# A change to a kernel

A Trainium2 kernel in raw Bass. Each change is traced through the code before it is run; then its result is given, and at the end why.

## The inputs

From the reference program:

~~~python
D_MODEL = 1024
BATCH = 1
SEQ = 256
DEPTH = 4
N_MIXERS = 3
HEAD_DIM = 64
N_HEADS = 12
MIX_WIDTH = N_HEADS * HEAD_DIM
N_MEM = 256
N_MEM_HEADS = 4
MEM_WIDTH = N_MEM_HEADS * HEAD_DIM
ROPE_DIM = HEAD_DIM // 4
ROPE_THETA = 500000.0
POS_OFFSET_RANGE = 8192
IDX_HEADS = 8
IDX_DIM = 64
TOPK_MAX = 256
QBLOCK_A = 64
DIL_PAIRS = ((128, 1), (512, 4), (2048, 16))
B_GROUP_HEADS = 4
B_V_DIM = MIX_WIDTH // B_GROUP_HEADS
MOBA_BLOCK = 256
MOBA_TOPK = 3
QBLOCK_C = 16
D_FF = -(-8 * D_MODEL // (3 * 256)) * 256
ALPHA = (2 * DEPTH) ** 0.25
BETA = (8 * DEPTH) ** -0.25
LN_EPS = 1e-5
WIDTH_A = 3 * MIX_WIDTH + IDX_HEADS * IDX_DIM + IDX_HEADS + IDX_DIM + MEM_WIDTH
WIDTH_BC = 3 * MIX_WIDTH + MEM_WIDTH
DEPTH_2 = 2
RW_HEADS = 8
RW_HEAD = 64
RW_DIM = RW_HEADS * RW_HEAD
RW_LORA_W = 64
RW_LORA_A = 64
RW_LORA_G = 128
RW_SPLITS = [RW_DIM, 2 * RW_DIM, 3 * RW_DIM, 3 * RW_DIM + RW_LORA_W,
             3 * RW_DIM + RW_LORA_W + RW_LORA_A]
SG_GROUPS = 4
SG_CHUNK = 128
def setup_inputs(seed=0):
    out = dict(first_inputs(seed))
    for name, value in second_inputs(seed + 1).items():
        if name != "x":
            out[name + "_2"] = value
    return out
def setup_inputs(seed=0):
    import zlib
    import numpy as np
    out = dict(_drawn_inputs(seed))
    spreads = {}
    factors = {'mem_ln_g': 8.0,
     'mem_ln_b': 5.239,
     'idx_kn_g': 6.04,
     'idx_kn_b': 8.0,
     'rw_w2_2': 8.0,
     'rw_a0_2': 2.786,
     'rw_k_k_2': 6.945,
     'rw_k_a_2': 4.851,
     'rw_gn_g_2': 8.0,
     'rw_gn_b_2': 8.0,
     'sg_ln_g_2': 8.0,
     'sg_ln_b_2': 8.0,
     'mla_q_norm_2': 8.0,
     'mla_kv_norm_2': 8.0,
     'moe_b_group_2': 8.0,
     'moe_b_expert_2': 8.0}
    for name, (base, spread) in spreads.items():
        noise = np.random.default_rng([zlib.crc32(name.encode()), seed]).standard_normal(out[name].shape)
        drawn = base * np.exp(spread * noise) if base else spread * noise
        out[name] = jnp.asarray(drawn.astype(out[name].dtype))
    for name, factor in factors.items():
        out[name] = (out[name] * factor).astype(out[name].dtype)
    return out
~~~

## The kernel

This version passes the check below. Parts that the changes do not touch are left out, as marked.

~~~python
import math
from contextlib import ExitStack, contextmanager
import numpy as np
import concourse.bass as bass
from concourse import mybir
ALU = mybir.AluOpType
ACT = mybir.ActivationFunctionType
AX = mybir.AxisListType
F32 = mybir.dt.float32
I32 = mybir.dt.int32
U32 = mybir.dt.uint32
P = 128
D = 1024
SEQ = 256
NT = SEQ // P
KD = D // P
# ... lines 17 to 34 left out
ALPHA_2 = (2 * DEPTH_2) ** 0.25
# ... lines 36 to 40 left out
AB_IN = RW_SHIFT + 1024
MLA_HEADS = 16
# ... lines 43 to 48 stand in the diff
TOGETHER = 4
ROUNDS = EXPERTS // TOGETHER
PIECES = 6 * TOGETHER
PLACES = P // TOGETHER
COLUMNS = EXPERTS
RING = 12
# ... lines 55 to 71 stand in the diff
    behind = [oldest[(count + n) % RING] for n in range(RING)]
    elsewhere = [s for s in cycle if s not in oldest][:rest - whole]
    last = behind[:rest - whole - len(elsewhere)] + elsewhere
    places = once + cycle * (whole // len(cycle)) + last
    taken, earlier = {}, []
    for m, s in enumerate(places):
        earlier.append(taken.get(s))
# ... lines 79 to 83 left out
FFN_HELD = 6
# ... lines 85 to 92 left out
FIRST_CHUNKS = (((2304, 512), (2816, 328), (0, 512), (512, 512), (1024, 512), (1536, 512), (2048, 256)), BC_CHUNKS, BC_CHUNKS)
# ... lines 94 to 110 left out
    lo = ROUTER_CONST + CONST_AT[name][0] - CONST_AT["numbers"][0]
    return slice(lo, lo + CONST_AT[name][1])
def mixer_const(name):
    lo = CONST_AT[name][0] - CONST_AT["rw_masks"][0]
# ... lines 115 to 118 left out
        at, n = CONST_AT[name]
# ... lines 120 to 145 left out
    put("places", np.tile(np.arange(PLACES), (P, 1)))
# ... lines 147 to 150 left out
class Tally:
    def __init__(self, sem, ahead=0):
        self.sem = sem
        self.n = -ahead
        self.turn = None
    def skip(self, k=1):
        self.n += k
    def next(self, k=1):
        self.n += k
        return self.value()
    def due(self):
        self.n += 1
        return self.turn is not None or self.n > 0
    def value(self):
        if self.turn is None:
            return self.n
        i, per = self.turn
        assert self.n > 0
        return i * per + self.n
@contextmanager
def rounds(eng, count, per):
    first = {t: t.n for t in per}
# ... lines 173 to 182 left out
def build(nc, A, out):
    ctx = ExitStack()
    with ctx:
        def sem(name):
            return ctx.enter_context(nc.semaphore(name))
        def psum(name, banks):
            return ctx.enter_context(nc.psum_tensor(name, [P, banks, 512], F32))
        ring = ctx.enter_context(nc.sbuf_tensor("ring", [P, RING, SLOT], F32))
# ... lines 191 to 200 left out
        def at(offset, *dims):
            n = math.prod(dims)
            assert offset + n <= ARENA, (offset, dims)
            v = arena[:, offset:offset + n]
            if len(dims) == 1:
                return v
            names = "abcde"[:len(dims)]
            return v.rearrange(f"p ({' '.join(names)}) -> p {' '.join(names)}",
                               **dict(zip(names, dims)))
        xT = at(0, KD, SEQ)
        mixT = at(2048, KD, SEQ)
        memT = at(4096, KD, SEQ)
        PROJ = 6144
# ... lines 214 to 235 left out
        x_sums = at(2048, 4, 4, P)
# ... lines 237 to 245 left out
        out_first, out_third = [spare_flat[:, 3072 + 512 * n:3584 + 512 * n] for n in range(2)]
        unit_silu = out_first.rearrange("p (i f) -> p i f", i=4)
        out_common, out_second = [at(PROJ + 6144 + 512 * n, 512) for n in range(2)]
# ... lines 249 to 255 left out
        def row_sums(kind):
            if kind == LATENT:
                more = late_row_sums.rearrange("p a b n -> p (a b) n")
                places = [mla_row_sums[:, n, :] for n in range(8)] + [more[:, n, :] for n in range(4)]
# ... lines 260 to 272 left out
        GATE = PROJ
# ... lines 274 to 286 left out
        places = at(GATE + 640, TOGETHER, PLACES)
        PAIR = GATE + 768
# ... lines 289 to 298 left out
        EXTRA = PAIR + 4352 + NT * D
# ... lines 300 to 324 left out
        rw_SA = at(5632, 2, 256)
        wmT = at(2048, SG_GROUPS, P)
        loraT = at(2560, NT, 2, P)
        sg_square = at(3072, 512)
        mla_first, mla_third = [at(PROJ + 3072 + 512 * n, 512) for n in range(2)]
        mla_v = at(PROJ, NT, MLA_HEADS * 64)
        mlaT = at(PROJ + 2048, 25, SEQ)
        mla_p = at(ATT, NT, MLA_IN)
        mla_qpe = at(ATT + 1088, NT, MLA_HEADS, 2, 32)
        mla_tmp = at(ATT + 3200, 4, 256)
        mla_kpe = at(ATT + 4224, NT, 4, 32)
        rope2 = at(ATT + 4480, 64)
        mla_qr = at(ATT + 4608, NT, MLA_HEADS * 32)
        latentT = at(2304, 4, SEQ)
# ... lines 339 to 344 stand in the diff
        root_in, root_out, root_power = roots[:, 0:2, :], roots[:, 2:4, :], roots[:, 4, :]
# ... lines 346 to 360 left out
        lin = psum("lin", 4)
        trp = psum("trp", 2)
        sco = psum("sco", 2)
        slot_full = [sem(f"slot_full{s}") for s in range(COLUMNS_PLACE + 1)]
        slots_used = sem("slots_used")
        x_loaded, second_tile_loaded, input_loaded = sem("x_loaded"), sem("second_tile_loaded"), sem("input_loaded")
        proj_done = sem("proj_done")
        tr_full, tr_done = sem("tr_full"), sem("tr_done")
        ln_done = sem("ln_done")
        y_taken = sem("y_taken")
        rope_done = sem("rope_done")
        logit_full = sem("logit_full")
# ... lines 373 to 383 left out
        tokens_summed, weights_summed = sem("tokens_summed"), sem("weights_summed")
# ... lines 385 to 390 stand in the diff
        first_half_loaded = sem("first_half_loaded")
# ... lines 392 to 418 left out
        dve_step = sem("dve_step")
# ... lines 420 to 451 left out
        def product_banks(u):
# ... lines 453 to 456 left out
            both = lambda bank: bank.rearrange("p (i j f) -> p i j f", i=2, f=P)
            return both(a), both(b)[:, 0, :, :], both(c), both(d)
        out_banks = {1: trp[:, 0, :], 6: trp[:, 1, :], 5: sco[:, 0, :], 2: lin[:, 0, :], 3: lin[:, 1, :], 7: lin[:, 2, :], 4: lin[:, 3, :]}
        def quarters(v):
            k, n = v.shape[1], v.shape[2]
            return [[v[:, a * k // 2:(a + 1) * k // 2, b * n // 2:(b + 1) * n // 2] for b in range(2)] for a in range(2)]
# ... lines 463 to 468 stand in the diff
        def _(sp):
            free = Tally(slots_used, ahead=RING)
            place = [0]
            def slot():
                if free.due():
                    sp.wait_ge(slots_used, free.value())
                s = place[0] % RING
                place[0] += 1
                return s
            def load(s, lo, hi, src):
# ... lines 479 to 481 left out
                sp.dma_start(dst, src).then_inc(slot_full[s], 16)
            def load_chunk(w, c, n, per=4):
                K = w.shape[0]
# ... lines 485 to 528 left out
            def load_moe(layer):
# ... lines 530 to 546 left out
                before = place[0]
# ... lines 548 to 556 left out
                for m, src in enumerate(sources()):
                    s = slots[m]
                    if earlier[m] is not None:
                        sp.wait_ge(slots_used, before + earlier[m] + 1)
                    elif s < RING:
                        sp.wait_ge(slots_used, before + (s - before) % RING - RING + 1)
                    elif s == X_PLACE:
                        sp.wait_ge(x_ordered, layer + 1)
# ... lines 565 to 570 stand in the diff
                        sp.wait_ge(logit_full, XA_HEADS * (layer + 1))
                    elif s == VALUES_PLACE and layer:
                        sp.wait_ge(pv_full, 2 * XA_HEADS * (layer + 1))
                    dst = slot_rows(s).rearrange("p (k n) -> p k n", k=src.shape[1])
                    if m < len(slots) - TOGETHER:
                        sp.dma_start(dst, src).then_inc(slot_full[s], 16)
                    else:
                        sp.dma_start(dst[:, :, 0:512], src[:, :, 0:512]).then_inc(first_half_loaded, 16)
                        last_halves.append((s, dst[:, :, 512:D], src[:, :, 512:D]))
                for s, dst, src in last_halves:
                    sp.dma_start(dst, src).then_inc(slot_full[s], 16)
                free.skip(len(slots))
                place[0] += len(slots)
                sp.wait_ge(overflow_known, layer + 1)
                overflow = sp.value_load(ints[0:1, 16 + layer:17 + layer], min_val=0, max_val=1)
                t_added = Tally(rest_added[layer])
                with sp.If(overflow):
                    sp.wait_ge(slots_used, place[0])
                    with rounds(sp, EXPERTS, {t_added: 1}) as i:
                        sp.wait_ge(rest_added[layer], t_added.next())
# ... lines 591 to 689 left out
            for n, (t, lo, hi) in enumerate(((1, 0, D), (0, 0, 512), (0, 512, D))):
                sp.wait_ge(ln_done, NT * (LAYER_NORMS - 1) + n + 1)
                sp.dma_start(out[0, t * P:(t + 1) * P, lo:hi], x[:, t, lo:hi]).then_inc(out_written, 16)
            sp.wait_ge(out_written, 16 * 3)
        @block.tensor
        def _(pe):
            full = [Tally(s) for s in slot_full]
            place = [0]
            t_proj = Tally(proj_done, ahead=2)
            t_tr = Tally(tr_done, ahead=2)
            t_ln = Tally(ln_done)
            t_rope = Tally(rope_done)
            t_exp = Tally(exp_done, ahead=2)
            t_p, t_pt = Tally(p_done), Tally(pt_done)
            t_pv = Tally(pv_done, ahead=4)
# ... lines 705 to 710 stand in the diff
            t_rows_made, t_heads_made = Tally(rows_made), Tally(heads_made)
            t_selected, t_out = Tally(selected), Tally(pair_out)
            t_gm = Tally(gm_done, ahead=2)
            t_vec, t_act = Tally(vec_for_pe), Tally(act_for_pe)
            tr_items = [0]
            lin_items = [0]
            pairs_done = [0]
            def slot(loads=1):
                s = place[0] % RING
                place[0] += 1
                pe.wait_ge(slot_full[s], full[s].next(16 * loads))
                return s
# ... lines 723 to 725 left out
            def mm(o, lhsT, rhs, start=True, stop=True, one_group=True):
                return nc.tensor.matmul(o, lhsT, rhs, start=start, stop=stop, skip_group_check=not one_group)
# ... lines 728 to 748 left out
            def output_products(kind, stored, behind_first, xT_free, loads=(1, 1, 1, 1), free_slots=0, bank_read=None):
                rows = []
                sums, heads = row_sums(kind), head_sums(kind)
                slots = []
                projection_slots.append((slots, stored, xT_free))
                def part(u, n):
                    (w11, third), (w21, w22) = quarters(rows[u])
                    h11, h12, h21, h22 = head_quarters(kind, u)
                    first, second, fourth = sums[u]
                    stationary = {1: h11, 2: h12, 3: heads[u][:, 2, :], 4: h22, 5: heads[u][:, 0, :], 6: heads[u][:, 1, :], 7: h21}[n]
                    moving = {1: w11[:, 0, :], 2: w21[:, 0, :], 3: w22[:, 0, :], 4: fourth, 5: first, 6: second, 7: third[:, 0, :]}[n]
# ... lines 760 to 850 left out
            def linear(srcT, K, N, fresh=False):
                for c, n in chunks_of(N):
                    linear_chunk(srcT, K, n, None, fresh and c == 0)
# ... lines 854 to 890 left out
            def x_columns(t, free_slots=0):
                pe.wait_ge(ln_done, t_ln.next())
                for b in range(0, KD, 4):
                    transposes([x[:, t, (b + j) * P:(b + j + 1) * P] for j in range(4)], free_slots if b == 0 else 0)
            def await_transposes(but=0):
                pe.wait_ge(tr_done, tr_items[0] - but)
# ... lines 897 to 1028 left out
            def ffn(second_tile=None):
                tokens = [[xT[:, 4 * k:4 * k + 4, t * P:(t + 1) * P] for k in range(2)] for t in range(NT)]
                weights = {}
                summed = t_tokens.n
# ... lines 1033 to 1035 left out
                def factors(u, n, j):
                    (w11, third), (w21, w22) = quarters(weights[u][j])
                    first, second, fourth = [weight_sums[:, u % 2, j, i, :, :] for i in range(3)]
                    return {1: (w11, tokens[0][0]), 2: (w21, tokens[0][1]), 3: (w22, x_sums[:, 3, :, :]), 4: (fourth, tokens[1][1]),
                            5: (first, x_sums[:, 0, :, :]), 6: (second, x_sums[:, 1, :, :]), 7: (third, x_sums[:, 2, :, :])}[n]
                def product(u, n):
                    a, b, c, d = product_banks(u)
                    o = {1: a[:, 0, :, :], 2: a[:, 1, :, :], 6: b, 5: c[:, 0, :, :], 7: c[:, 1, :, :], 3: d[:, 0, :, :], 4: d[:, 1, :, :]}[n]
                    for j in range(2):
                        w, moving = factors(u, n, j)
                        for k in range(4):
                            last = mm(o[:, j, :], w[:, k, :], moving[:, k, :], start=k == 0, stop=k == 3)
                        if n == 3:
                            last.then_inc(slots_used, 1)
                    return last
# ... lines 1051 to 1090 left out
                def part(u, n):
                    (w11, third), (w21, w22) = quarters(rows[u])
                    h12, h21, h22, h11 = [hidden[:, u, i, :] for i in range(4)]
                    first, second, fourth = [hidden_sums[:, u, i, :] for i in range(3)]
                    stationary = {1: h11, 2: h12, 3: fourth, 4: h22, 5: first, 6: second, 7: h21}[n]
                    moving = {1: w11[:, 0, :], 2: w21[:, 0, :], 3: w22[:, 0, :], 4: kept_sums[:, u % FFN_HELD, :], 5: late_sums[:, u % 3, 0, :],
# ... lines 1097 to 1119 left out
                for u in held:
                    if u == held[-2]:
# ... lines 1122 to 1149 stand in the diff
                        pe.wait_ge(proj_done, t_proj.value())
                    lin_items[0] += 1
                    if not w:
                        w += [ring[:, slot(), 0:per * n].rearrange("p (k n) -> p k n", k=per) for _ in range(KD // per)]
                    for k in range(KD):
                        last = mm(lin[:, t, 0:n], xT[:, k, t * P:(t + 1) * P], w[k // per][:, k % per, :], start=k == 0, stop=k == KD - 1)
# ... lines 1156 to 1213 left out
                parts = [slice(64 * e, 64 * e + 64) for e in range(2)]
# ... lines 1215 to 1365 left out
            def mla():
# ... lines 1367 to 1401 left out
                await_transposes()
# ... lines 1403 to 1416 left out
                await_transposes()
                pairs = []
                for b in range(MLA_HEADS // 2):
                    both = [slice(64 * e, 64 * e + 64) for e in range(2)]
                    pairs.append(([[(mlaT[r, b, :], mlaT[r, 8 + b, :]), (mlaT[r, 17 + b, :], mlaT[r, 16, :])] for r in both],
                                  [[mla_v[:, k, 64 * (2 * b + e):64 * (2 * b + e) + 64] for k in range(NT)] for e in range(2)], True))
# ... lines 1423 to 1432 stand in the diff
                    even_lin()
# ... lines 1434 to 1447 stand in the diff
                        cross_turn(h + n)
                    if h == 0:
                        pe.wait_ge(proj_done, t_proj.n + 2)
# ... lines 1451 to 1483 left out
            def moe(layer):
# ... lines 1485 to 1518 left out
                slots, _ = expert_slots(place[0], layer)
# ... lines 1520 to 1539 left out
                def expert_parts(k):
                    parts = []
# ... lines 1542 to 1822 left out
            for layer in range(SECOND_LAYERS):
# ... lines 1824 to 1839 left out
                if layer + 1 < SECOND_LAYERS:
# ... lines 1841 to 1844 left out
                    x_columns(0)
                    x_columns(1, 1)
# ... lines 1847 to 1849 left out
        def _(act):
            used = Tally(slots_used)
# ... lines 1852 to 1857 stand in the diff
            lin_items = [0]
            proj_items = [0]
            pairs_done = [0]
            def even_lin():
                lin_items[0] += lin_items[0] % 2
            def evacuate_linear(K, N, dst):
                evacuate_chunks(K, chunks_of(N), dst)
            def evacuate_chunks(K, chunks, dst):
                for lo, n in chunks:
                    act.wait_ge(slots_used, used.next(max(1, K // 512)))
# ... lines 1868 to 1870 left out
                    nc.scalar.activation(dst[:, :, lo:lo + n], lin[:, pair:pair + 2, 0:n],
                                         ACT.Copy).then_inc(proj_done, 1)
            def evacuate_transposes(dst, rows=P, scale=1.0):
# ... lines 1874 to 1876 left out
                shape = dst.shape
# ... lines 1878 to 1886 left out
            def attend_pairs(kinds, between=None):
                base, count = pairs_done[0], len(kinds)
                pairs_done[0] += count
                def exps(i, e):
# ... lines 1891 to 1894 left out
                    for t in range(NT):
                        c = logit_columns(t, causal_pair)
                        p = pair_P[j % 3][:, e, c]
                        last = nc.scalar.activation(p, p if causal_pair else logit_bank(j, e)[:, c], ACT.Exp, bias=pair_max[:, j % 3, e, t:t + 1],
                                                    scale=-1.0 if causal_pair else 1.0)
# ... lines 1900 to 1964 left out
            def mixer_ab():
# ... lines 1966 to 2038 left out
                def correction(t, e):
                    rs = slice(64 * e, 64 * e + 64)
                    act.wait_ge(sa_full, 2 * t + e + 1)
                    nc.scalar.activation(rw_SA[rs, :, :], lin[rs, 0:2, 256 * t:256 * t + 256], ACT.Copy, scale=-1.0).then_inc(sa_done, 1)
                correction(0, 0)
                act.wait_ge(wt_full, 1)
                for t in range(NT):
                    nc.scalar.activation(rw_WT[:, t, :].rearrange("p (a e s) -> p e a s", a=4, e=2),
                                         sco[:, :, 256 * t:256 * t + 256].rearrange("p e (a s) -> p e a s", a=4), ACT.Copy).then_inc(wt_done, 1)
                for t, e in ((0, 1), (1, 0), (1, 1)):
# ... lines 2049 to 2051 left out
                    nc.scalar.activation(rw_rS[rs, t, :].rearrange("p (a o d) -> p o a d", o=2, d=64),
                                         sco[rs, :, 256 * t:256 * t + 256].rearrange("p o (a d) -> p o a d", a=4), ACT.Copy).then_inc(rs_done, 1)
# ... lines 2054 to 2057 left out
            def evacuate_columns(dst, chunks, scale=1.0):
                for c in chunks:
                    act.wait_ge(slots_used, used.next(2))
                    pair = 2 * (lin_items[0] % 2)
                    lin_items[0] += 1
# ... lines 2063 to 2068 stand in the diff
                lin_items[0] += 1
                proj_items[0] += 1
                nc.scalar.activation(dst, lin[:, pair, :].rearrange("p (a b) -> p a b", a=2), ACT.Copy).then_inc(proj_done, 1)
            def mla():
                def evacuate_full(dst, scale=1.0):
                    act.wait_ge(lin_full, t_lin.next())
                    pair = 2 * (lin_items[0] % 2)
# ... lines 2076 to 2080 left out
                    nc.scalar.activation(dst, src, ACT.Copy, scale=scale).then_inc(proj_done, 1)
# ... lines 2082 to 2091 left out
                used.skip(2 + 2)
                for b in range(0, 8, 2):
                    evacuate_transposes(mlaT[:, 17 + b:19 + b, :], scale=96 ** -0.5)
                evacuate_transposes(mlaT[:, 16:17, :])
                attend_pairs([True] * (MLA_HEADS // 2))
                first_product(mla_first)
# ... lines 2098 to 2112 stand in the diff
                    if h == 0:
# ... lines 2114 to 2181 left out
            for layer in range(FIRST_LAYERS):
                kind = kind_of(layer)
                proj = projA if kind == 0 else projBC
                chunks = FIRST_CHUNKS[kind]
# ... lines 2186 to 2277 left out
        def _(pool):
# ... lines 2279 to 2292 left out
            def mix_values(t):
                lo, n = AB_VALUES
                ps, before = p_ab[:, t, lo:lo + n], shifted_values[t]
# ... lines 2296 to 2304 left out
            def make_rows(matrix, sums):
                (w11, w12), (w21, w22) = [[q[:, 0, :] for q in both] for both in quarters(matrix)]
                first, second, fourth = sums
# ... lines 2308 to 2311 left out
            def make_heads(quarter, sums):
                h11, h12, h21, h22 = quarter
                first, second, fourth = [sums[:, i, :] for i in range(3)]
# ... lines 2315 to 2347 left out
        def _(dve):
            used = Tally(slots_used)
            t_step = Tally(dve_step)
            t_proj = Tally(proj_done)
            t_act, t_pe = Tally(act_for_vec), Tally(pe_for_vec)
            t_logit = Tally(logit_full)
            t_exp, t_pt = Tally(exp_done), Tally(pt_full, ahead=2)
            t_dots, t_added = Tally(dots_done), Tally(score_added)
# ... lines 2356 to 2361 stand in the diff
            t_taken = Tally(y_taken)
            t_combined, t_selection, t_selected = Tally(combined), Tally(selection_used), Tally(selected)
# ... lines 2364 to 2366 left out
            ring_fill = [0] * RING
            place = [0]
            def passed(n, loads=1):
                for _ in range(n):
                    ring_fill[place[0] % RING] += 16 * loads
                    place[0] += 1
                used.skip(n)
            def own_slot(loads):
                s = place[0] % RING
                passed(1, loads)
                dve.wait_ge(slot_full[s], ring_fill[s])
# ... lines 2378 to 2463 left out
            def add_groups(u):
                dve.wait_ge(unit_exps, u + 1)
                first, second, third = [[unit_P[u][:, :, unit_columns(t, g)] for t in range(NT)] for g in range(3)]
# ... lines 2467 to 2481 left out
            def attend_pairs(masks, blocks, between=None):
# ... lines 2483 to 2499 left out
                def store(i):
                    j = base + i
                    bank = lin[:, 2 + j % 2, :]
# ... lines 2503 to 2517 left out
            def cross_attention():
                def maxima(h):
                    dve.wait_ge(logit_full, t_logit.next())
                    V.tensor_reduce(negmax[:, h % 2, :], sco[:, h % 2, :].rearrange("p (t k) -> p t k", t=NT), AX.X, ALU.max, negate=True).then_inc(smax_done, 1)
                def normalised(h):
# ... lines 2523 to 2525 left out
                    if t_pt.due():
                        dve.wait_ge(pt_full, t_pt.value())
# ... lines 2528 to 2530 left out
                for h in range(0, XA_HEADS, 2):
                    for n in range(2):
# ... lines 2533 to 2538 stand in the diff
                    for i, h in enumerate((0, 2, 1, 3, 4, 6, 5, 7)):
# ... lines 2540 to 2566 left out
            def sum_weights(matrices, firsts, seconds, fourths):
                parts = [quarters(w) for w in matrices]
# ... lines 2569 to 2585 left out
            def sum_rows(base, u):
# ... lines 2587 to 2589 left out
                sum_weights([matrix], *[[late_sums[:, u % 3, i, :].unsqueeze(1)] for i in range(2)],
                            [kept_sums[:, u % FFN_HELD, :].unsqueeze(1)]).then_inc(rows_summed, 1)
            def sum_hidden(units):
                h12, h21, h22, h11 = [hidden[:, units, i, :] for i in range(4)]
                first, second, fourth = [hidden_sums[:, units, i, :] for i in range(3)]
                V.tensor_tensor(first, h21, h22, ALU.add).then_inc(dve_step, 1)
                dve.wait_ge(dve_step, t_step.next())
                V.tensor_tensor(second, first, h11, ALU.subtract).then_inc(dve_step, 1)
# ... lines 2598 to 2607 stand in the diff
                V.tensor_tensor(second, first, x11, ALU.subtract).then_inc(tokens_summed, 1)
                dve.wait_ge(tokens_summed, t_tokens.next())
                V.tensor_tensor(fourth, x12, second, ALU.subtract).then_inc(tokens_summed, 1)
                t_tokens.skip(1)
            def ffn():
                base = place[0]
                sum_tokens()
                for u in range(FFN_UNITS):
# ... lines 2616 to 2625 left out
                    V.tensor_tensor(unit_parts[:, 0:2, :, :], unit_common.unsqueeze(1).to_broadcast([P, 2, 2, P]), c, ALU.add).then_inc(dve_step, 1)
# ... lines 2627 to 2629 left out
                    dve.wait_ge(slots_used, used.next(2))
# ... lines 2631 to 2638 left out
                    elif u == FFN_UNITS - 1:
                        sum_hidden(slice(u, u + 1))
                for u in range(2, FFN_UNITS):
                    sum_rows(base, u)
                t_used_sums.skip(2)
                used.skip(-2 * FFN_UNITS)
            def add_products_and_normalise(alpha, out_first=out_first, out_third=out_third):
                complete = used.n
                s = own_slot(2)
                def step(ins):
                    ins.then_inc(dve_step, 1)
                    dve.wait_ge(dve_step, t_step.next())
                def half(t, h):
                    return x[:, t, 512 * h:512 * h + 512]
                def measure(t, h):
                    return V.bn_stats(bn[:, t, h * 6:h * 6 + 6], half(t, h))
                def scale_and_add(t, h, sums):
                    return V.scalar_tensor_tensor(half(t, h), half(t, h), alpha, sums, ALU.mult, ALU.add)
                def add(t, h, n):
                    return V.tensor_tensor(half(t, h), half(t, h), out_banks[n], ALU.add)
                dve.wait_ge(act_for_vec, t_act.next())
                scale_and_add(0, 0, out_first)
                dve.wait_ge(pe_for_vec, t_pe.next())
                step(V.tensor_tensor(out_common, out_first, out_banks[6], ALU.add))
                dve.wait_ge(pe_for_vec, t_pe.next())
                step(V.tensor_tensor(out_second, out_common, out_banks[5], ALU.add))
                dve.wait_ge(pe_for_vec, t_pe.next())
                add(0, 0, 2)
                step(scale_and_add(0, 1, out_second))
                dve.wait_ge(pe_for_vec, t_pe.next())
                add(0, 1, 3).then_inc(y_taken, 1)
                dve.wait_ge(y_taken, t_taken.next())
                measure(0, 0)
                step(measure(0, 1))
                scaled(x, 0, s)
                scale_and_add(1, 1, out_second)
                dve.wait_ge(slots_used, complete)
                step(V.tensor_tensor(out_third, out_common, out_banks[7], ALU.add))
                add(1, 1, 7)
                step(scale_and_add(1, 0, out_third))
                measure(1, 1)
                dve.wait_ge(pe_for_vec, t_pe.next())
                add(1, 0, 4).then_inc(y_taken, 1)
                dve.wait_ge(y_taken, t_taken.next())
                step(measure(1, 0))
                scaled(x, 1, s)
# ... lines 2685 to 2956 left out
                settle(V.tensor_scalar(places, ring[:, s, router_const("places")].unsqueeze(1).to_broadcast([P, TOGETHER, PLACES]), 1.0, None, ALU.add))
# ... lines 2958 to 3152 left out
            for layer in range(FIRST_LAYERS):
# ... lines 3154 to 3217 left out
                add_products_and_normalise(ALPHA)
            for layer in range(SECOND_LAYERS):
                if layer % 2 == 0:
                    mixer_ab()
                else:
                    mla()
# ... lines 3224 to 3236 stand in the diff
                moe(layer)
_INS = ["x", "mem", "positions", "mem_ln_g", "mem_ln_b", "w_in_a", "idx_kn_g", "idx_kn_b", "w_in_b", "w_in_c", "w_mem_kv",
# ... lines 3239 to 3261 left out
~~~

## The check

Each version is built for the chip and then run in the instruction-level simulator with its race detector on. The run must end, and the outputs must be finite and agree with the reference within bounds. A version can fail by a data race, a semaphore race, a deadlock, NaN or inf, wrong values, a read of memory that it has not written, or a refusal by the build. The simulator fills memory that was never written with NaN and refuses most reads of bytes that still belong to an earlier tile.

## Change 1, to the kernel above

~~~diff
--- before.py
+++ after.py
@@ -43,6 +43,7 @@
 MLA_IN = 256 + 256 + 32
 RMS_EPS = 1e-6
 XA_HEADS = 4
+XA_SCALE = (D // XA_HEADS) ** -0.5
 GROUPS, PER_GROUP = 4, 8
 EXPERTS = GROUPS * PER_GROUP
 MOE_FF = 512
@@ -55,17 +56,20 @@
 SLOT = 2048
 EXPERT_EXTRA = 6
 VALUES_PLACE, MEMORY_PLACE, KEYS_PLACE, X_PLACE, COLUMNS_PLACE = [RING + EXPERT_EXTRA + n for n in range(5)]
+SUMS_PLACES = [RING + EXPERT_EXTRA - 2, RING + EXPERT_EXTRA - 1]
 EARLY_MEMORY = (0, D + 512)
 def expert_slots(first, layer):
     oldest = [(first + s) % RING for s in range(RING)]
-    free = [RING + s for s in range(EXPERT_EXTRA)]
+    free = [RING + s for s in range(EXPERT_EXTRA) if RING + s not in SUMS_PLACES]
     if layer + 1 < SECOND_LAYERS:
-        once = free + [VALUES_PLACE] + oldest[0:4] + [KEYS_PLACE] + oldest[4:10] + [COLUMNS_PLACE] + oldest[10:] + [X_PLACE]
-        cycle = free + oldest[0:10] + [COLUMNS_PLACE] + oldest[10:] + [X_PLACE]
+        once = (free + [VALUES_PLACE] + oldest[0:3] + SUMS_PLACES + oldest[3:5] + [KEYS_PLACE] + oldest[5:10] + [COLUMNS_PLACE]
+                + oldest[10:] + [X_PLACE])
+        cycle = free + oldest[0:3] + SUMS_PLACES + oldest[3:10] + [COLUMNS_PLACE] + oldest[10:] + [X_PLACE]
         count = ROUNDS * PIECES + 2 * len(EARLY_MEMORY)
     else:
         once = []
-        cycle = free + [MEMORY_PLACE] + oldest[0:6] + [KEYS_PLACE, VALUES_PLACE] + oldest[6:11] + [COLUMNS_PLACE] + oldest[11:] + [X_PLACE]
+        cycle = (free + [MEMORY_PLACE] + oldest[0:4] + SUMS_PLACES + oldest[4:6] + [KEYS_PLACE, VALUES_PLACE] + oldest[6:11]
+                 + [COLUMNS_PLACE] + oldest[11:] + [X_PLACE])
         count = ROUNDS * PIECES
     rest = count - len(once)
     whole = rest - rest % len(cycle)
@@ -339,6 +343,10 @@
         xa_v = at(PROJ, NT, D)
         xa_qT = at(PROJ + 2048, KD, SEQ)
         second_memT = spare[:, 0, :].rearrange("p (k q) -> p k q", k=KD)
+        memory_sums = at(PROJ + 2048, 4, 4, P)
+        chunk_sums = [at(offset, 3, 4, 256) for offset in (PROJ + 4096, EXTRA + (SUMS_PLACES[0] - RING) * SLOT)]
+        CHUNK = EXTRA + (SUMS_PLACES[0] - RING) * SLOT + 3072
+        chunk_copy, chunk_common, chunk_pair = at(CHUNK, 256), at(CHUNK + 256, 256), at(CHUNK + 512, 2, 256)
         xa_kT = spare[:, 1, :].rearrange("p (k q) -> p k q", k=KD)
         xa_late_v = at(4096, NT, 512)
         xa_head_v = [xa_v[:, :, 0:256], at(5120, NT, 256)] + [xa_late_v[:, :, 256 * n:256 * n + 256] for n in range(2)]
@@ -385,6 +393,8 @@
         first_products, first_copied = sem("first_products"), sem("first_copied")
         middle_products, unit_complete, unit_silu_done = sem("middle_products"), sem("unit_complete"), sem("unit_silu_done")
         rows_made, heads_made = sem("rows_made"), sem("heads_made")
+        chunk_first, chunk_copied = sem("chunk_first"), sem("chunk_copied")
+        chunk_summed, chunk_middle = sem("chunk_summed"), sem("chunk_middle")
         rows_summed, rows_sums_used = sem("rows_summed"), sem("rows_sums_used")
         selected, selection_used = sem("selected"), sem("selection_used")
         x_ordered, columns_read = sem("x_ordered"), sem("columns_read")
@@ -463,6 +473,12 @@
         ffn_columns = []
         mixer_slots = {}
         projection_slots = []
+        chunk_banks = []
+        def banks_of_chunk(pair):
+            other = 2 - pair
+            return [lin[:, bank, :].rearrange("p (i n) -> p i n", i=2) for bank in (pair, pair + 1, other, other + 1)]
+        def chunk_quarters(places):
+            return [[w[:, :, 256 * b:256 * b + 256] for b in range(2)] for w in places]
         UNIT_ITEMS = [(u, g) for u in range(2) for g in range(3)]
         block = ctx.enter_context(nc.Block())
         @block.sync
@@ -565,6 +581,8 @@
                         sp.wait_ge(y_added, layer * NT * (ROUNDS + 2) + NT)
                     elif s == COLUMNS_PLACE:
                         sp.wait_ge(columns_read, layer + 1)
+                    elif s in SUMS_PLACES:
+                        sp.wait_ge(logit_full, XA_HEADS * layer + 3)
                     elif s == MEMORY_PLACE or s < RING + EXPERT_EXTRA and layer:
                         sp.wait_ge(slots_used, before - RING + 2)
                     elif s == KEYS_PLACE:
@@ -705,6 +723,7 @@
             t_dots = Tally(dots_done, ahead=2)
             t_h = Tally(h_done)
             t_tokens, t_weights = Tally(tokens_summed), Tally(weights_summed)
+            t_chunk = Tally(chunk_summed)
             t_complete, t_copied, t_rows = Tally(unit_complete), Tally(first_copied), Tally(rows_summed)
             t_y = Tally(y_added)
             t_taken = Tally(y_taken)
@@ -1122,28 +1141,67 @@
                         x_columns(0)
                     last = part(u, 4)
                 last.then_inc(pe_for_vec, 1)
-            def linear_columns(srcT, chunks, between=None, inside=None, fresh=False):
-                for c in range(chunks):
-                    pair = 2 * (lin_items[0] % 2)
-                    lin_items[0] += 1
-                    if t_proj.due():
-                        pe.wait_ge(proj_done, t_proj.value())
-                    w = []
-                    for _ in range(2):
-                        w.append(ring[:, slot(), :].rearrange("p (k n) -> p k n", k=4))
-                    for blk in range(4):
-                        if c == 0 and blk == 3 and between is not None:
-                            between()
-                            pe.wait_ge(y_taken, t_taken.n)
-                        if c == 1 and blk == 2 and inside is not None:
-                            inside()
-                        o = lin[:, pair + blk // 2, blk % 2 * SEQ:(blk % 2 + 1) * SEQ]
-                        for k in range(KD):
-                            if fresh and c + blk == 0 and k % 4 == 0:
-                                await_transposes(1 - k // 4)
-                            last = mm(o, w[k // 4][:, k % 4, blk * P:(blk + 1) * P], srcT[:, k, :], start=k == 0, stop=k == KD - 1)
-                            if blk == 3 and k % 4 == 3:
-                                last.then_inc(slots_used, 1)
+            def first_keys(between):
+                pair = 2 * (lin_items[0] % 2)
+                lin_items[0] += 1
+                if t_proj.due():
+                    pe.wait_ge(proj_done, t_proj.value())
+                w = [ring[:, slot(), :].rearrange("p (k n) -> p k n", k=4) for _ in range(2)]
+                for blk in range(4):
+                    if blk == 3:
+                        between()
+                        pe.wait_ge(y_taken, t_taken.n)
+                    o = lin[:, pair + blk // 2, blk % 2 * SEQ:(blk % 2 + 1) * SEQ]
+                    for k in range(KD):
+                        if blk == 0 and k % 4 == 0:
+                            await_transposes(1 - k // 4)
+                        last = mm(o, w[k // 4][:, k % 4, blk * P:(blk + 1) * P], second_memT[:, k, :], start=k == 0, stop=k == KD - 1)
+                        if blk == 3 and k % 4 == 3:
+                            last.then_inc(slots_used, 1)
+            def chunk_by_seven(srcT, sums, by_columns, fresh=False, behind_second=None):
+                pair = 2 * (lin_items[0] % 2)
+                lin_items[0] += 2
+                chunk_banks.append(pair)
+                if t_proj.due():
+                    pe.wait_ge(proj_done, t_proj.value())
+                (w11, third), (w21, w22) = chunk_quarters([ring[:, slot(), :].rearrange("p (k n) -> p k n", k=4) for _ in range(2)])
+                first, second, fourth = [chunk_sums[(t_chunk.n + 1) % 2][:, i, :, :] for i in range(3)]
+                tokens = [[srcT[:, 4 * k:4 * k + 4, t * P:(t + 1) * P] for k in range(2)] for t in range(NT)]
+                factors = {1: (w11, tokens[0][0]), 2: (w21, tokens[0][1]), 3: (w22, sums[:, 3, :, :]), 4: (fourth, tokens[1][1]),
+                           5: (first, sums[:, 0, :, :]), 6: (second, sums[:, 1, :, :]), 7: (third, sums[:, 2, :, :])}
+                a, b, c, d = banks_of_chunk(pair)
+                bank = {1: a[:, 0, :], 2: a[:, 1, :], 6: b[:, 0, :], 5: c[:, 0, :], 7: c[:, 1, :], 3: d[:, 0, :], 4: d[:, 1, :]}
+                def product(n):
+                    w, moving = factors[n]
+                    if by_columns:
+                        for j in range(2):
+                            for k in range(4):
+                                last = mm(bank[n][:, j * P:(j + 1) * P], w[:, k, j * P:(j + 1) * P], moving[:, k, :], start=k == 0, stop=k == 3)
+                    else:
+                        for k in range(4):
+                            last = mm(bank[n], moving[:, k, :], w[:, k, :], start=k == 0, stop=k == 3)
+                    return last
+                summed = t_tokens.n
+                if fresh:
+                    t_tokens.skip(4)
+                product(1).then_inc(chunk_first, 1)
+                product(2)
+                if behind_second is not None:
+                    behind_second()
+                if t_proj.due():
+                    pe.wait_ge(proj_done, t_proj.value())
+                pe.wait_ge(chunk_summed, t_chunk.next())
+                product(4)
+                for i, n in enumerate((7, 5, 6)):
+                    if fresh:
+                        pe.wait_ge(tokens_summed, summed + i + 1)
+                    last = product(n)
+                    if n == 7:
+                        last.then_inc(slots_used, 1)
+                last.then_inc(chunk_middle, 1)
+                if fresh:
+                    pe.wait_ge(tokens_summed, summed + 4)
+                product(3).then_inc(slots_used, 1)
             def mixer_ab():
                 def held_chunk(n, per, t, w):
                     if t_proj.due():
@@ -1423,10 +1481,19 @@
                 first, last_values = attend_pairs(pairs)
                 output_products(LATENT, [[(pair_stored, first + 2 * u + 2)] for u in range(4)], last_values, (pair_logits, first + 1))
             def memory_attention(layer):
+                def second_columns():
+                    x_columns(1, 2)
+                    if layer:
+                        await_transposes()
+                    ffn_columns.append(tr_items[0])
                 if layer == 0:
                     even_lin()
-                    linear_columns(second_memT, 2, lambda: x_columns(1, 2), None, True)
-                    linear(second_memT, D, D)
+                    ffn_columns.append(tr_items[0])
+                    first_keys(second_columns)
+                    chunk_by_seven(second_memT, memory_sums, True, True)
+                    for _ in range(2):
+                        chunk_by_seven(second_memT, memory_sums, False)
+                    await_transposes()
                 else:
                     await_transposes()
                     x_columns(0)
@@ -1434,14 +1501,14 @@
                     pe.wait_ge(y_taken, t_taken.n - 1)
                     for _ in memory_values(*half_bank()):
                         pass
-                    x_columns(1, 2)
+                    await_transposes()
                     pe.wait_ge(y_taken, t_taken.n)
-                await_transposes()
                 def first_scores():
                     pe.wait_ge(proj_done, t_proj.n + 1)
                     for h in range(2):
                         cross_scores(h)
-                linear_columns(xT, 2, None, first_scores)
+                chunk_by_seven(xT, x_sums, True, True, second_columns if layer else None)
+                chunk_by_seven(xT, x_sums, True, False, first_scores)
                 first = t_pv.n + 4
                 for h in range(0, XA_HEADS, 2):
                     for n in range(2):
@@ -1852,6 +1919,7 @@
             t_tr, t_smax, t_pt, t_pv = Tally(tr_full), Tally(smax_done), Tally(pt_full), Tally(pv_full)
             t_dots, t_added = Tally(dots_full), Tally(score_added, ahead=2)
             t_first, t_complete = Tally(first_products), Tally(unit_complete)
+            t_chunk_first = Tally(chunk_first)
             t_vec, t_pe = Tally(vec_for_act), Tally(pe_for_act)
             t_lin = Tally(lin_full)
             tr_items = [0]
@@ -2063,6 +2131,13 @@
                     proj_items[0] += 1
                     nc.scalar.activation(dst[:, 4 * c:4 * c + 4, :].rearrange("p a b -> p (a b)"),
                                          lin[:, pair:pair + 2, :].rearrange("p a b -> p (a b)"), ACT.Copy, scale=scale).then_inc(proj_done, 1)
+            def first_of_chunk(scale=1.0):
+                pair = 2 * (lin_items[0] % 2)
+                lin_items[0] += 2
+                proj_items[0] += 2
+                used.skip(2)
+                act.wait_ge(chunk_first, t_chunk_first.next())
+                nc.scalar.activation(chunk_copy, banks_of_chunk(pair)[0][:, 0, :], ACT.Copy, scale=scale).then_inc(chunk_copied, 1)
             def evacuate_half(dst):
                 act.wait_ge(slots_used, used.next())
                 pair = 2 * (lin_items[0] % 2)
@@ -2098,15 +2173,15 @@
             def memory_attention(layer):
                 even_lin()
                 if layer == 0:
-                    evacuate_columns(xa_kT, range(2))
-                    evacuate_linear(D, D, xa_v)
+                    evacuate_columns(xa_kT, (0,))
+                    for _ in range(3):
+                        first_of_chunk()
                 else:
                     evacuate_half(xa_head_v[0])
-                scale = (D // XA_HEADS) ** -0.5
-                evacuate_columns(xa_qT, (0,), scale)
+                for _ in range(2):
+                    first_of_chunk(XA_SCALE)
                 for h in range(2):
                     cross_exponents(h)
-                evacuate_columns(xa_qT, (1,), scale)
                 for h in range(0, XA_HEADS, 2):
                     for n in range(2):
                         cross_turned(h + n)
@@ -2356,6 +2431,8 @@
             t_silu, t_h = Tally(silu_done), Tally(h_done)
             t_first, t_middle, t_unit_silu = Tally(first_copied), Tally(middle_products), Tally(unit_silu_done)
             t_complete, t_tokens, t_used_sums = Tally(unit_complete), Tally(tokens_summed), Tally(rows_sums_used)
+            t_chunk_copied, t_chunk_middle = Tally(chunk_copied), Tally(chunk_middle)
+            summed_chunks, chunk_slots = [0], []
             t_root = Tally(root_done)
             t_gm, t_gm_done = Tally(gm_full), Tally(gm_done)
             t_y = Tally(y_added)
@@ -2533,6 +2610,8 @@
                         maxima(h + n)
                     for n in range(2):
                         normalised(h + n)
+                    if h == 0:
+                        add_chunk(columns_of_chunk(xa_qT, 1), XA_SCALE)
             def score_keys(proj):
                 n = 0
                 for t in range(NT):
@@ -2598,10 +2677,52 @@
                 V.tensor_tensor(h21, h11, h21, ALU.subtract)
                 dve.wait_ge(dve_step, t_step.next())
                 V.tensor_tensor(fourth, h12, second, ALU.subtract)
-            def sum_tokens():
+            def sum_chunk(ahead=0):
+                s = [(place[0] + ahead) % RING, (place[0] + ahead + 1) % RING]
+                chunk_slots.append(used.n + ahead)
+                for n in s:
+                    dve.wait_ge(slot_full[n], ring_fill[n] + 16)
+                if not ahead:
+                    passed(2)
+                (w11, w12), (w21, w22) = chunk_quarters([ring[:, n, :].rearrange("p (k n) -> p k n", k=4) for n in s])
+                first, second, fourth = [chunk_sums[(summed_chunks[0] + 1) % 2][:, i, :, :] for i in range(3)]
+                summed_chunks[0] += 1
+                V.tensor_tensor(first, w12, w11, ALU.subtract).then_inc(dve_step, 1)
+                dve.wait_ge(dve_step, t_step.next())
+                V.tensor_tensor(w12, w22, w12, ALU.subtract)
+                V.tensor_tensor(second, w22, first, ALU.subtract).then_inc(dve_step, 1)
+                dve.wait_ge(dve_step, t_step.next())
+                V.tensor_tensor(fourth, w21, second, ALU.subtract).then_inc(chunk_summed, 1)
+            def add_chunk(parts, scale=None):
+                a, b, c, d = banks_of_chunk(chunk_banks.pop(0))
+                before = chunk_slots.pop(0)
+                def add(dst, product, other):
+                    if len(dst.shape) == 3 and len(product.shape) == 2:
+                        product, other = [v.rearrange("p (j s) -> p j s", j=2) for v in (product, other)]
+                    if scale is None:
+                        return V.tensor_tensor(dst, other, product, ALU.add)
+                    return V.scalar_tensor_tensor(dst, product, scale, other, ALU.mult, ALU.add)
+                dve.wait_ge(chunk_copied, t_chunk_copied.next())
+                dve.wait_ge(slots_used, before + 1)
+                add(parts[0][0], a[:, 1, :], chunk_copy)
+                dve.wait_ge(chunk_middle, t_chunk_middle.next())
+                add(chunk_common, b[:, 0, :], chunk_copy).then_inc(proj_done, 1)
+                dve.wait_ge(proj_done, t_proj.next())
+                add(chunk_pair, c, chunk_common.unsqueeze(1).to_broadcast([P, 2, 256])).then_inc(dve_step, 1)
+                dve.wait_ge(dve_step, t_step.next())
+                add(parts[1][1], c[:, 0, :], chunk_pair[:, 1, :])
+                add(parts[1][0], d[:, 1, :], chunk_pair[:, 1, :])
+                dve.wait_ge(slots_used, before + 2)
+                add(parts[0][1], d[:, 0, :], chunk_pair[:, 0, :]).then_inc(proj_done, 1)
+                t_proj.skip(1)
+            def columns_of_chunk(dstT, c):
+                return [[dstT[:, 4 * c + 2 * b:4 * c + 2 * b + 2, t * P:(t + 1) * P] for b in range(2)] for t in range(NT)]
+            def rows_of_chunk(dst, lo):
+                return [[dst[:, t, lo + 256 * b:lo + 256 * b + 256] for b in range(2)] for t in range(NT)]
+            def sum_tokens(srcT=xT, sums=x_sums):
                 dve.wait_ge(tr_done, ffn_columns.pop(0))
-                (x11, x12), (x21, x22) = [[xT[:, 4 * k:4 * k + 4, t * P:(t + 1) * P] for k in range(2)] for t in range(NT)]
-                first, second, third, fourth = [x_sums[:, i, :, :] for i in range(4)]
+                (x11, x12), (x21, x22) = [[srcT[:, 4 * k:4 * k + 4, t * P:(t + 1) * P] for k in range(2)] for t in range(NT)]
+                first, second, third, fourth = [sums[:, i, :, :] for i in range(4)]
                 V.tensor_tensor(third, x11, x21, ALU.subtract).then_inc(tokens_summed, 1)
                 V.tensor_tensor(first, x21, x22, ALU.add).then_inc(tokens_summed, 1)
                 dve.wait_ge(tokens_summed, t_tokens.next(2))
@@ -3224,13 +3345,25 @@
                 passed(4)
                 if layer % 2 == 0:
                     add_and_normalise(ALPHA_2)
+                    passed(1 + 2)
+                    t_proj.skip(1)
+                    sum_tokens(second_memT, memory_sums)
+                    sum_chunk()
+                    sum_chunk()
+                    add_chunk(columns_of_chunk(xa_kT, 1))
+                    sum_chunk()
+                    add_chunk(rows_of_chunk(xa_v, 0))
+                    sum_tokens()
+                    sum_chunk()
+                    add_chunk(rows_of_chunk(xa_v, 512))
                 else:
+                    sum_chunk(2)
                     add_products_and_normalise(ALPHA_2, mla_first, mla_third)
-                if layer == 0:
-                    passed(1 + 4)
-                    t_proj.skip(2)
-                passed(4 + 4 if layer == 0 else 1 + 4)
-                t_proj.skip(2 + 2 if layer == 0 else 1 + 2)
+                    passed(1 + 2)
+                    t_proj.skip(1)
+                    sum_tokens()
+                sum_chunk()
+                add_chunk(columns_of_chunk(xa_qT, 0), XA_SCALE)
                 cross_attention()
                 passed(4)
                 add_and_normalise(ALPHA_2)
~~~

### Trace

1. Hunks in the diff's order.
- `XA_SCALE` is added.
- `SUMS_PLACES` becomes the last two extra expert places, and the `expert_slots` order is rewritten around them.
- `memory_sums`, two `chunk_sums` buffers, `chunk_copy`, `chunk_common` and `chunk_pair` are added in the arena.
- Semaphores `chunk_first`, `chunk_copied`, `chunk_summed` and `chunk_middle` are added, with helpers `banks_of_chunk` and `chunk_quarters`.
- Sync waits `logit_full` before loading a sums place.
- TensorE: `linear_columns` becomes `first_keys` plus `chunk_by_seven`, and `memory_attention` is reordered.
- ScalarE: `first_of_chunk` replaces evacuations.
- VectorE: `sum_chunk`, `add_chunk`, a generalised `sum_tokens`, and a new call order per layer.

2. Expert places. `EXPERT_EXTRA` = 6, so the sums places are 16 and 17 and `free` keeps 12 to 15. For the non-last layer, `once` has 4+1+3+2+2+1+5+1+2+1 = 22 entries, the number the old list had (6+1+4+1+6+1+2+1). The new `cycle` keeps 20 entries, the last layer's 22. No place is lost.

3. Extra bytes. Places 16 and 17 span 4096 floats. The second `chunk_sums` takes 3·4·256 = 3072, and `CHUNK` starts at +3072 with 256+256+512 = 1024. The total is exactly 4096.

4. Is the algebra right? With `first` = w12−w11, `third` = w22−w12, `second` = w22−first and `fourth` = w21−second, output (0,0) is P1+P2. `chunk_common` is P1+P6, and `chunk_pair` adds P5 or P7. Output (1,1) is P1+P6+P7+P5, (1,0) adds P4 to the P7 member, and (0,1) adds P3 to the P5 member. These are the seven-product formulas. `w12` is rewritten in place only after a `dve_step` wait on its reader, and TensorE reads `third` only after `chunk_summed`.

5. Banks and `proj_done`, layer 0. `even_lin` gives `first_keys` banks 0 and 1. `lin_items` is then odd, and each chunk adds 2, so `pair` stays 2: a and b are banks 2 and 3, c and d are 0 and 1. The second due wait in chunk 1 covers the ScalarE evacuation of `first_keys` before product 4 writes bank 1. Between chunks, the first due wait is met by the `chunk_common` add (a and b read) and the second by the last add (c and d read). Could ScalarE overwrite `chunk_copy` early? It needs the next `chunk_first`, which sits behind that first due wait; this closes.

6. Could two producers meet one `proj_done` wait? ScalarE's last increment is needed by TensorE before product 4, then comes `chunk_middle`, and only then VectorE's increment. The order is fixed.

7. Same-bank overlap. `product(1).then_inc(chunk_first, 1)` is followed at once by `product(2)`. ScalarE reads a[:,0] while TensorE may write a[:,1]. Likewise `add(parts[1][0], d[:, 1, :], ...)` stands before `dve.wait_ge(slots_used, before + 2)`, while product 3 writes d[:,0]. The bytes are disjoint, but the Trainium skill's PSUM page says two engines on one bank × quadrant collide whatever the columns. This is a real exposure on the chip. Whether the check reports it for disjoint halves is not shown by a printed line, and the similar FFN lines for product 1 are left out. It stays open as possible.

8. Wait cycle? The VectorE order in layer 0 is sum 1, sum 2, add 1, sum 3, add 2, token sums, sum 4, add 3, sum 5, add 4, then add 5 inside cross attention. TensorE's chunk n needs sum n and add n−1, and each precedes its need. Chunk 5's `first_scores` waits `proj_done` at `t_proj.n + 1`, where chunk 5's first due has already advanced the tally once; that value is chunk 4's second increment, which VectorE supplies before cross attention. `add_chunk` of chunk 5 comes after the first two maxima and normalisations, whose scores TensorE issues in that callback. No cycle appears.

9. Which `chunk_sums` buffer serves which chunk? Both engines use (chunks so far + 1) % 2. Layer 0 calls `sum_chunk` four times in its branch and once after: five. The indices are 1,0,1,0,1. Buffer reuse is safe: sum 3 follows add 1, which waited for product 3 of chunk 1. `memory_sums` shares `xa_qT`'s bytes, and its last reader, chunk 3, is finished before add 4 writes there.

10. Layer 1. `summed_chunks` is 5, so `sum_chunk(2)` takes index (5+1)%2 = 0, the buffer at `PROJ + 4096`. It spans `PROJ+4096` to `PROJ+7168`: `first` at +4096, `second` at +5120, `fourth` at +6144 to +7168. TensorE's `t_chunk.n` is also 5, so it reads the same buffer.

11. What writes there between? The call right after `sum_chunk(2)` is `add_products_and_normalise(ALPHA_2, mla_first, mla_third)`. It replaces only `out_first` and `out_third`. It still writes `out_common` and `out_second`, which are `at(PROJ + 6144 + 512 * n, 512)`: +6144 to +6656 and +6656 to +7168. These are exactly the 1024 floats of `fourth`.

12. Is TensorE's read before or after that overwrite? Product 4 of chunk 6 comes behind `second_columns`, whose `x_columns(1, 2)` waits `ln_done` from the second token tile. VectorE reaches that norm only after writing both buffers. The read is therefore ordered behind the overwrite: it finds the mixer's output sums where the weight sum should be.

13. Effect. P4 enters `parts[1][0]` of `xa_qT` chunk 0, so the queries of tokens 128 to 255 for columns 0 to 255 (head 0 of four) take a product with unrelated finite data. The scores, softmax, attention and then the MoE input of layer 1 change for half the tokens. Chunk 7 uses index 1 and is intact. Nothing rewrites `fourth` after step 11.

14. Ranking. The same-bank overlap of step 7 would come earlier, but it depends on timing and on how half-bank accesses are judged. The overwritten `fourth` happens on every schedule and stays finite. The forecast is a run that ends with wrong values, with a PSUM bank race as the second candidate.

Verdict before the run: it gives wrong values (chance of passing: 7 in 100).

### Result

The version failed with a data race.

~~~text
PsumBankConflict: PSUM bank conflict (core 0): Activation READ(lin) and the earlier PE WRITE(lin) both use PSUM bank 2, partitions 0-31, and nothing orders them: the earlier instruction is PE instruction #5346 and engine Activation is only synchronized with PE instructions through #5338.
Prior Instruction I-7883 :  PE Matmult out=[dt.float32@lin_set+1408:[[2048, 128], [1, 128]]] in=[dt.float32@spare_set+1792:[[4096, 128], [1, 128]], dt.float32@ring_set+13952:[[24576, 128], [1, 128]]] start_tensor_calc=False stop_tensor_calc=True tile_size=(128, 128) tile_position=(0, 0) 
Current Instruction I-12928 : ACT Activation wait:S[chunk_first]>=1 out=[dt.float32@arena_set+24576:[[25600, 128], [1, 256]]] in=[dt.float32@lin_set+1024:[[2048, 128], [1, 256]], 0, 1, 0] func=ActivationFunctionType.Copy  update:S[chunk_copied]++1
~~~

## Trying a fix

Step 7 found it: PE #5346 is `product(2)` in bank 2, columns 384 onward, while ScalarE, ordered only through #5338, copies that bank after `chunk_first`. The increment belongs on product 2. Product 3's bank needs the same order, and step 11's overwritten `fourth` needs a later sum.

~~~diff
--- before.py
+++ after.py
@@ -1185,6 +1185,6 @@
                 if fresh:
                     t_tokens.skip(4)
-                product(1).then_inc(chunk_first, 1)
-                product(2)
+                product(1)
+                product(2).then_inc(chunk_first, 1)
                 if behind_second is not None:
                     behind_second()
@@ -2712,6 +2712,6 @@
                 dve.wait_ge(dve_step, t_step.next())
                 add(parts[1][1], c[:, 0, :], chunk_pair[:, 1, :])
+                dve.wait_ge(slots_used, before + 2)
                 add(parts[1][0], d[:, 1, :], chunk_pair[:, 1, :])
-                dve.wait_ge(slots_used, before + 2)
                 add(parts[0][1], d[:, 0, :], chunk_pair[:, 0, :]).then_inc(proj_done, 1)
                 t_proj.skip(1)
@@ -3358,7 +3358,7 @@
                     add_chunk(rows_of_chunk(xa_v, 512))
                 else:
-                    sum_chunk(2)
                     add_products_and_normalise(ALPHA_2, mla_first, mla_third)
-                    passed(1 + 2)
+                    passed(1)
+                    sum_chunk()
                     t_proj.skip(1)
                     sum_tokens()
~~~

ScalarE now reads bank `a` behind both of its products, and VectorE reads `d` behind product 3; TensorE waits for neither reader in between, so no cycle arises. The moved sum takes the same slots, own slot plus one passed before it, and the same `used.n`, and precedes `sum_tokens`. It then survives the mixer's sums. What remains is an overlap with a buffer in a left-out line, or another hidden race. Chance of passing: 72 in 100.

The patched version passed the check.

The pass confirms that the named pair is now ordered and that the three edits end without a deadlock, a refusal or wrong values; no edit was run alone, and the patched version was not run on a chip. The patch cures the fault. It gives up three overlaps: ScalarE's copy with product 2, VectorE's `d[:, 1, :]` add with product 3, and layer 1's first weight sums with the mixer's last products.

## Why change 1 failed

The deciding rule is in the message and on the Trainium skill's PSUM page: ordering goes by bank × quadrant, not by bytes. Before the change, ScalarE read its banks in `evacuate_columns` only after `act.wait_ge(slots_used, used.next(2))`, which the last block's matmuls raised. A chip would be harmed where the accesses overlap: the page gives `PSUM_COLLISION` and mostly wrong data in colliding reads.

The trace in hindsight. Step 7 found the exact pair and the rule, then left it "open as possible" because "whether the check reports it for disjoint halves is not shown". Step 14 ranked it below a value fault because "it depends on timing". That is false for the check: the message faults the pair because "nothing orders them", whatever the moment of each access. Yet the check runs with a race detector on and fails a version for a data race, and the page says disjoint columns still collide. The printed `then_inc` on product 1 gives no order for product 2, so the report was to be expected ahead of any layer 1 value.

The printed offsets of steps 10 and 11 hold: `fourth` and `out_common`/`out_second` both cover PROJ+6144 to PROJ+7168. The patched version takes the sums after those writes. The wrong values that the overlap would give were never shown.

Step 2 miscounts the last layer's `cycle`: it has 23 entries before and after, not 22. No place is lost, so the conclusion stands.

To carry over. When a change packs two products into one PSUM bank and signals a reader between them, treat the later product's write as conflicting with that read even at disjoint columns. An unordered pair of accesses by two engines in one bank × quadrant ranks ahead of a later wrong value.
